# A change to a kernel

A Trainium2 kernel in raw Bass. Each change is traced through the code before it is run; then its result is given, and at the end why.

## The inputs

From the reference program:

~~~python
D_MODEL = 1024
BATCH = 1
SEQ = 512
DEPTH = 2
DEC_BATCH = 8
DEC_SEQ = 4
PAST_LEN = 2048
PAGE_SIZE = 128
SSM_GROUP = 16
N_GROUPS = D_MODEL // SSM_GROUP
SSM_STATE = 64
HEAD_DIM = 64
N_HEADS = D_MODEL // HEAD_DIM
N_KV_HEADS = 4
Q_PER_KV = N_HEADS // N_KV_HEADS
WINDOW = 128
NUM_BUCKETS = 32
MAX_DISTANCE = 128
D_FF = ((8 * D_MODEL // 3 + 127) // 128) * 128
CONV_WIDTH = 3
PLE_DIM = 256
N_A_LAYERS = DEPTH // 2
N_B_LAYERS = DEPTH - N_A_LAYERS
EPS = 1e-6
kernel_name = 'yoco_s5_swa_sink_convffn_step'
~~~

The reference program's inputs, by name, type and shape:

~~~text
x_prompt: float32 [1, 512, 1024]
x_sample: float32 [8, 4, 1024]
state_ssm_re: float32 [1, 8, 64, 64]
state_ssm_im: float32 [1, 8, 64, 64]
state_ffn_conv: float32 [2, 8, 2, 5632]
cache_k_win: float32 [8, 128, 4, 64]
cache_v_win: float32 [8, 128, 4, 64]
p_prompt: float32 [2, 1, 512, 256]
p_sample: float32 [2, 8, 4, 256]
g_mix: float32 [2, 1024]
g_ffn: float32 [2, 1024]
g_ple: float32 [2, 1024]
ssm_lam_re: float32 [1, 64, 64]
ssm_lam_im: float32 [1, 64, 64]
ssm_log_dt: float32 [1, 64]
ssm_b_re: float32 [1, 64, 64, 16]
ssm_b_im: float32 [1, 64, 64, 16]
ssm_c_re: float32 [1, 64, 16, 64]
ssm_c_im: float32 [1, 64, 16, 64]
ssm_d: float32 [1, 1024]
w_glu: float32 [1, 1024, 2048]
b_glu: float32 [1, 2048]
g_kv: float32 [1024]
w_k: float32 [1024, 256]
w_v: float32 [1024, 256]
k_norm: float32 [64]
w_q: float32 [1, 1024, 1024]
q_norm: float32 [1, 64]
sinks: float32 [1, 16]
w_o: float32 [1, 1024, 1024]
rel_bias: float32 [32, 16]
w_up: float32 [2, 1024, 5632]
conv_w: float32 [2, 3, 5632]
conv_b: float32 [2, 5632]
w_down: float32 [2, 2816, 1024]
w_ple_in: float32 [2, 256, 1024]
w_ple_gate: float32 [2, 1024, 1024]
~~~

## The kernel

This version passes the check below. Parts that the changes do not touch are left out, as marked.

~~~python
import math
from contextlib import ExitStack
import numpy as np
import concourse.bass as bass
from concourse import mybir
F32 = mybir.dt.float32
F32R = mybir.dt.float32r
I32 = mybir.dt.int32
ALU = mybir.AluOpType
ACT = mybir.ActivationFunctionType
AX_X = mybir.AxisListType.X
P = 128
D = 1024
KC = D // P
SEQ = 512
NSEQ = 8
STEPS = 4
NTOK = SEQ + NSEQ * STEPS
HT = NTOK // 2
HP = SEQ // 2
# ... lines 21 to 39 left out
NBUCK = 32
MAXD = 128
PLE = 256
SLOT = 11
# ... lines 44 to 54 left out
def constants():
    c = np.zeros((P, C_W), np.float32)
    c[:, C_ID:C_ID + P] = np.eye(P, dtype=np.float32)
    for x in range(BW):
        d = BW - P - 1 - x
        if 0 <= d <= WIN:
            half = NBUCK // 2
            if d < half:
                b = d
            else:
                f = np.log(np.float32(d) / np.float32(half)) / np.float32(math.log(MAXD / half))
                b = min(half + int(np.float32(f) * np.float32(NBUCK - half)), NBUCK - 1)
# ... lines 67 to 82 left out
        self.eng, self.sem, self.base, self.k, self.i, self.per = eng, sem, 0, 0, None, 0
# ... lines 84 to 95 left out
def build(nc, x_prompt, x_sample, state_ssm_re, state_ssm_im, state_ffn_conv, cache_k_win, cache_v_win,
# ... lines 97 to 99 left out
          y_prompt, y_sample, ssm_re_p, ssm_im_p, ssm_re_s, ssm_im_s, conv_p, conv_s,
          k_win_p, v_win_p, k_win_s, v_win_s):
    with ExitStack() as ctx:
        sems = {}
        def shared(name):
# ... lines 105 to 111 left out
                    return "norm_total", int(stage[1]) - 1
                if what == "h":
                    return "residual_added", KC * (int(stage[1]) - 1)
                return "norm_" + what, KC * ("n1", "n2", "n3", "xq", "n4", "n5").index(stage)
            if stage in ("up0", "up1"):
                return "up_" + what, FC * int(stage[2]) * (2 if what in ("tail", "last", "newest", "tap") else 1)
            if stage in ("ple0", "ple1"):
# ... lines 119 to 125 stand in the diff
                sems[name] = ctx.enter_context(nc.semaphore(name))
            return sems[name]
        def before(name):
            return shared(name)[1]
        base = (nc.sbuf_base + 31) // 32 * 32
        room = (nc.sbuf_usable_end - base) // 32 * 32
        ctx.enter_context(nc.sbuf_tensor("arena", [P, room // 4 - 8], F32))
# ... lines 133 to 141 left out
        H = perm("H", [P, KC, NTOK])
        n_at = perm.at
        NH = perm("NH", [P, KC, NTOK], F32R)
        nl_at = perm.at
        NL = perm("NL", [P, KC, NTOK], F32R)
# ... lines 147 to 149 left out
        SPL = perm("SPL", [P, 2, 2, SLOT, P], F32R)
        wk_at = perm.at
        WK = perm("WK", [P, 4, WKW])
        RSTD = perm("RSTD", [P, NTOK])
# ... lines 154 to 162 left out
        NEW = WK[:, 1, 0:NTOK]
        GATE = WK[:, 2, 0:NTOK]
        SG = WK[:, 3, 0:NTOK]
# ... lines 166 to 187 left out
        XS = nc.alloc_sbuf_tensor_at("XS", [P, CH, D], F32, offset=perm.at)
# ... lines 189 to 222 left out
        PTH = ff("PTH", [P, 2, NTOK], F32R)
        PTL = ff("PTL", [P, 2, NTOK], F32R)
        CT = ff("CT", [P, 2 * FC, 18])
        CSP = CT[:, :, 0:2 * NSEQ]
        TT = ff("TT", [P, NTOK])
# ... lines 228 to 231 left out
        YS = yst("YS", [P, 4, D])
        YSS = yst("YSS", [32, D])
        HSMP = yst("HSMP", [P, KC, 32])
# ... lines 235 to 266 left out
        ACC = ctx.enter_context(nc.psum_tensor("ACC", [P, 4, 512], F32))
        SS = ctx.enter_context(nc.psum_tensor("SS", [P, 2, 512], F32))
        MI = ctx.enter_context(nc.psum_tensor("MI", [P, 2, 512], F32))
# ... lines 270 to 283 left out
        def acc(u):
            return ACC[:, 2 * u:2 * u + 2, 0:HT]
# ... lines 286 to 332 left out
        def _(sp):
# ... lines 334 to 370 left out
            def stream(name, parts, begin=0):
                def turn(i, free):
                    for u in range(2):
                        if free:
                            sp.wait_ge(sem("split_done"), i * 2 + (strip_of(name, u) - 1))
                        todo = parts(i, u)
                        for dst, src in todo:
                            sp.dma_start(dst, src).then_inc(LOAD[u], 64 // len(todo))
# ... lines 379 to 447 left out
        def _(pool):
# ... lines 449 to 499 left out
            pool.wait_ge(sem("h_ready"), KC)
            def split(name, i, u, kt, count):
# ... lines 502 to 507 left out
                PIN.tensor_scalar(hi, RAW[:, u, 0:kt, :], 1.0, 1.0, ALU.mult, ALU.mult).then_inc(sem("high_done"), 1)
                pool.wait_ge(sem("high_done"), n + 1)
                PIN.tensor_tensor(lo, RAW[:, u, 0:kt, :], hi.bitcast(F32), ALU.subtract).then_inc(sem("split_done"), 1)
# ... lines 511 to 526 left out
            def scale(g):
                w0, w = span(g)
# ... lines 529 to 533 left out
            for name, n in order:
                kt = {"down": SLOT, "ple": KC + 2}.get(name.rstrip("01"), KC)
# ... lines 536 to 549 left out
        def _(pe):
            mm = nc.tensor.matmul
            tr = nc.tensor.transpose
            def turn(out, in_, rows):
                return tr(out, in_, IDN[0:rows, 0:rows])
# ... lines 555 to 557 left out
            mm(SS[:, 0, 64:96], SEL[:], LD2[:], start=True, stop=True).then_inc(sem("lam_turned"), 1)
            pe.wait_ge(sem("g_in"), 16)
            mm(SS[:, 1, :], SEL[:], G2[:], start=True, stop=True).then_inc(sem("g_made"), 1)
# ... lines 561 to 585 left out
            turn(ACC[:, 0, 0:V_N], VECS[:], V_N).then_inc(sem("vec_made"), 1)
# ... lines 587 to 610 left out
            def turn_b(f):
                pe.wait_ge(sem("pc_ready"), f // 4 + 1)
                pe.wait_ge(sem("uz_done"), len(XG))
                for x in range(2):
                    if f:
                        pe.wait_ge(sem("bt_done"), 2 * f + x - 1)
# ... lines 617 to 620 left out
                    last.then_inc(sem("bt_made"), 1)
# ... lines 622 to 635 left out
            def inputs(f):
                pe.wait_ge(sem("bt_done"), 2 * f + 2)
                if f:
                    pe.wait_ge(sem("v_taken"), f)
                    pe.wait_ge(sem("vsm_done"), f)
# ... lines 641 to 650 left out
            def outputs(f):
# ... lines 652 to 662 left out
                pe.wait_ge(sem("h_ready"), f + 1)
# ... lines 664 to 670 left out
                last.then_inc(sem("y_made"), 1)
            def turn_z(f):
                pe.wait_ge(sem("y_taken"), f + 1)
                if f >= 2:
                    pe.wait_ge(sem("z_split"), f - 1)
# ... lines 676 to 679 left out
                last.then_inc(sem("z_turned"), 1)
# ... lines 681 to 703 left out
            def strip(name, i, u, per=2):
                pe.wait_ge(sem("split_done"), i * per + (strip_of(name, u) + 1))
            def glu(i, between=(None, None)):
                for u in range(2):
# ... lines 708 to 711 left out
                    product(u, acc(u), KC, 0, ZH, ZL, True, True).then_inc(sem("strip_done"), 1)
            pe.wait_ge(sem("v_taken"), KC)
            pe.wait_ge(sem("vsm_done"), KC)
# ... lines 715 to 717 left out
            product(0, acc(0), 2, KC - 2, ZH, ZL, False, True, w0=KC - 2, ready="z_split").then_inc(sem("strip_done"), 1)
# ... lines 719 to 726 left out
            product(1, acc(1), KC, 0, ZH, ZL, True, True).then_inc(sem("strip_done"), 1)
# ... lines 728 to 731 left out
            mm(MI[0:16, 0, 0:BW], RB[:], OHB[:], start=True, stop=True).then_inc(sem("rb_made"), 1)
            with pe.Fori(2, KC - 1) as i:
                glu(i)
            def turn_past(l):
# ... lines 736 to 739 left out
                for c in range(2 * FC):
                    turn(MI[:, c // FC, 16 * (c % FC):16 * (c % FC) + 16], CST[:, P * c:P * c + P], 16)
                for c in range(2):
                    last = turn(MI[:, c, 16 * FC:16 * FC + 32], PST[0:32, 4, P * c:P * c + P], 32)
                last.then_inc(sem("cs_turned%d" % l), 1)
            def turn_ple(l):
                pe.wait_ge(sem("cs_done%d" % l), 1 + before("cs_done%d" % l))
                pe.wait_ge(sem("cs_low%d" % l), 1 + before("cs_low%d" % l))
                for c in range(2):
                    for b in range(4):
                        last = turn(MI[:, c, P * b:P * b + P], PST[:, b, P * c:P * c + P], P)
                last.then_inc(sem("p_made%d" % l), 1)
            glu(KC - 1, between=(turn_past, turn_ple))
            def up(l):
                name, norm = "up%d" % l, "n%d" % (1 + 3 * l)
                def one(i, s_, u, ready=None):
                    strip(name, i, u)
                    return product(u, up_acc(s_, u), KC, 0, NH, NL, True, True, ready=ready).then_inc(sem("strip_done"), 1)
# ... lines 758 to 760 left out
                one(0, 0, 0, norm + "_split")
# ... lines 762 to 764 left out
                one(0, 0, 1)
                pe.wait_ge(sem(norm + "_root"), 1 + before(norm + "_root"))
                one(1, 1, 0)
                pe.wait_ge(sem("p_done%d" % l), 1 + before("p_done%d" % l))
                one(1, 1, 1)
                with pe.Fori(1, FC // 2) as j:
                    for s_ in range(2):
                        pe.wait_ge(sem(name + "_low"), j * 2 + (s_ - 1) + before(name + "_low"))
                        one(j * 2 + s_, s_, 0)
                        pe.wait_ge(sem(name + "_prod"), j * 2 + (s_ - 1) + before(name + "_prod"))
                        one(j * 2 + s_, s_, 1)
            def down(l):
                name, norm, upn = "down%d" % l, "n%d" % (2 + 3 * l), "up%d" % l
                def turn_last(g):
# ... lines 779 to 783 left out
                    for c in range(4):
                        last = turn(MI[0:18, g % 2, P * c:P * c + P], CT[:, 4 * g + c, :], P)
                    last.then_inc(sem("ct_made%d" % l), 1)
                def one(i, v, first=False, start=False, groups=((), ())):
                    for u in range(2):
                        pe.wait_ge(sem("split_done"), i * 4 + (strip_of(name, 2 * v + u) + 1))
                        if u == 0 and not start:
                            pe.wait_ge(sem(norm + "_h"), i * 2 + (v - 1) + before(norm + "_h"))
                        last = product(u, acc(v), SLOT, SLOT * u, AH, AL, u == 0, u == 1,
                                       ready=upn + "_low" if first else None)
                        last.then_inc(sem("strip_done"), 1)
                        for g in groups[u]:
                            turn_last(g)
                pe.wait_ge(sem(upn + "_low"), FC - 1 + before(upn + "_low"))
                one(0, 0, True, True, groups=((0, 1), (2, 3)))
                one(0, 1, False, True, groups=((4, 5), (6, 7)))
                one(1, 0, groups=((8, 9), (10,)))
                one(1, 1)
                with pe.Fori(2, KC // 2) as i:
                    one(i, 0)
                    one(i, 1)
            def ple(l):
                name, norm = "ple%d" % l, "n%d" % (3 + 3 * l)
                def one(i, u, ready=None, start=False):
                    strip(name, i, u)
                    if not start:
                        pe.wait_ge(sem(norm + "_h"), i * 2 + (u - 1) + before(norm + "_h"))
                    product(u, acc(u), KC, 0, NH, NL, True, True, ready=ready)
                    if ready:
                        total("n%d" % (2 + 3 * l))
                        pe.wait_ge(sem("ct_done%d" % l), FC // 2 + before("ct_done%d" % l))
                    else:
                        pe.wait_ge(sem(name + "_in"), i * 2 + u + before(name + "_in"))
                    product(u, MI[:, :, 0:HT], 2, 0, PTH, PTL, True, True, w0=KC).then_inc(sem("strip_done"), 1)
# ... lines 818 to 823 stand in the diff
                        pe.wait_ge(sem("y_done"), m)
                    for b in range(4):
                        at_ = HT * (b // 2) + P * (b % 2)
                        last = turn(SS[:, u, P * b:P * b + P], (SQ, TT[:])[u][:, at_:at_ + P], P)
# ... lines 828 to 834 stand in the diff
                    one(i, 1)
# ... lines 836 to 845 stand in the diff
            pe.wait_ge(sem("n3_h"), KC - 1 + before("n3_h"))
            def head_sums(n):
                pe.wait_ge(sem("head_sq"), n + 1)
                for h in range(2):
                    last = mm(SS[:, h, 0:HT], BONES[:], SQ[:, HT * h:HT * h + HT], start=True, stop=True)
                last.then_inc(sem("head_summed"), 1)
            def turn_values(c):
# ... lines 853 to 857 left out
                for b in range(4):
                    last = turn(MI[:, 0, P * b:P * b + P], VT[:, c, block_at(b):block_at(b) + P], P)
                last.then_inc(sem("tok_made"), 1)
            def turn_samples():
                pe.wait_ge(sem("tok_done"), 2)
                pe.wait_ge(sem("head_done"), KC + 2)
                for c in range(2):
                    turn(MI[0:32, 0, P * c:P * c + P], KN[:, c, SEQ:NTOK], P)
                    last = turn(MI[0:32, 0, 256 + P * c:256 + P * c + P], VTS[:, c, :], P)
                last.then_inc(sem("tok_made"), 1)
            def turn_keys():
                pe.wait_ge(sem("tok_done"), 3)
                for c in range(2):
                    last = turn(MI[:, 0, P * c:P * c + P], KN[:, c, SEQ - P:SEQ], P)
                last.then_inc(sem("tok_made"), 1)
            def turn_cache(hf):
# ... lines 874 to 876 left out
                for p2 in range(2):
                    for b in range(4):
                        last = turn(MI[:, p2, P * b:P * b + P], KCS[:, b, P * p2:P * p2 + P], P)
                last.then_inc(sem("kct_made"), 1)
            for s in range(KC):
# ... lines 882 to 884 left out
                product(s % 2, acc(s % 2), KC, 0, XQH, XQL, True, True,
# ... lines 886 to 892 left out
            for s in range(3):
                pe.wait_ge(sem("split_done"), strip_of("kv", s) + 1)
                pe.wait_ge(sem("kvq_taken"), s + KC - 1)
                product(s % 2, acc(s % 2), KC, 0, NH, NL, True, True,
# ... lines 897 to 899 left out
            S = ACC[:].rearrange("p (g a) (b n) -> p g (a b) n", g=2, b=2)
            def scores(g):
                if g >= 2:
                    pe.wait_ge(sem("att_max"), 4 * (g - 1))
                if units[g] is None:
                    pe.wait_ge(sem("smp_placed"), 1)
                    for p2 in range(2):
                        for b in range(NSEQ):
                            for a in range(2):
                                rows = head_rows(a)
                                mm(S[:, g % 2, 2 * a + p2, 0:P], QM[rows, p2, b, :], KCT[rows, p2, b, :],
                                   start=b == 0, stop=b == NSEQ - 1, skip_group_check=True)
                        for a in range(2):
                            rows = head_rows(a)
                            last = mm(S[:, g % 2, 2 * a + p2, P:P + 32], QC[rows, p2, :], KN[rows, p2, SEQ:NTOK],
                                      start=True, stop=True, skip_group_check=True)
                else:
                    p2, r0, n = units[g]
                    k0, tok = span(g)[0], block_at(n)
                    for j in range(2):
                        for a in range(2):
                            rows = head_rows(a)
                            last = mm(S[:, g % 2, 2 * a + j, k0:2 * P], QN[rows, 4 * p2 + r0 + j, tok:tok + P],
                                      KN[rows, p2, P * (n - 1) + k0:P * (n + 1)], start=True, stop=True, skip_group_check=True)
                last.then_inc(sem("att_scored"), 1)
            def turn_probs(g):
# ... lines 926 to 928 left out
                for kb in range(span(g)[0] // P, 2):
                    for j in range(4):
                        n = 32 if units[g] is None and kb else P
                        last = turn(MI[0:n, kb, P * j:P * j + P], probs(g)[:, j, P * kb:P * kb + n], P)
# ... lines 933 to 969 left out
            product(1, acc(1), 6, 2, NH, NL, False, True, w0=2).then_inc(sem("strip_done"), 1)
# ... lines 971 to 984 left out
            def wo(i, u):
                strip("wo", i, u)
                pe.wait_ge(sem("n4_h"), i * 2 + (u - 1) + before("n4_h"))
                product(u, acc(u), KC, 0, XQH, XQL, True, True).then_inc(sem("strip_done"), 1)
# ... lines 989 to 996 left out
            product(0, acc(0), 2, 6, XQH, XQL, False, True, w0=6).then_inc(sem("strip_done"), 1)
            product(1, acc(1), 6, 2, XQH, XQL, False, True, w0=2).then_inc(sem("strip_done"), 1)
# ... lines 999 to 1009 left out
        def _(act):
            chain = Chain(act, sem("act_chain"))
            A = nc.scalar.activation
            def copy(out, in_, **kw):
                return A(out, in_, ACT.Copy, **kw)
# ... lines 1015 to 1017 left out
            def square(name, m, src, first=False):
# ... lines 1019 to 1021 left out
                A(SQ, src, ACT.Square).then_inc(sem(name + "_sq"), 1)
            def high_square(name, m, g0, dst, first=False):
# ... lines 1024 to 1027 left out
                A(dst[:, m, :], H[:, m, :], ACT.Copy, scale=gain).then_inc(sem(name + "_high"), 1)
                A(SQ, H[:, m, :], ACT.Square).then_inc(sem(name + "_sq"), 1)
            def root(name):
# ... lines 1031 to 1034 left out
                A(halves(RSTD[:]), SS[:, :, 0:HT], ACT.Sqrt, bias=EPSB[:], scale=1.0 / D).then_inc(sem(name + "_root"), 1)
            def high(name, of, g0, dst):
                with act.Fori(0, KC) as i:
                    act.wait_ge(sem(of + "_h"), i + 1 + before(of + "_h"))
                    A(dst[:, i, :], H[:, i, :], ACT.Copy, scale=VEC[:, bass.ds(i + g0, 1)]).then_inc(sem(name + "_high"), 1)
# ... lines 1040 to 1052 left out
            copy(GS[:], SS[:, 1, :]).then_inc(sem("g_copied"), 1)
# ... lines 1054 to 1056 left out
            for j in range(CH):
# ... lines 1058 to 1060 left out
                A(junk, XS[0:NC_, j, :], ACT.Square, accum_out=SSQ[0:NC_, j:j + 1]).then_inc(sem("x_squared"), 1)
            act.wait_ge(sem("ones_set"), 1)
            act.wait_ge(sem("x_squared"), CH)
            A(RST[0:NC_, :], SSQ[0:NC_, :], ACT.Sqrt, bias=EPSB[0:NC_, :], scale=1.0 / D).then_inc(sem("rs_root"), 1)
            for r in range(2):
                act.wait_ge(sem("c_made"), r + 1)
                copy(CA[:, r, :, 0, :], ACC[:, r, :].rearrange("p (q c) -> p q c", c=CG), scale=1.0 - 2.0 * r).then_inc(sem("c_turned"), 1)
# ... lines 1068 to 1081 left out
            for g, (h, b0, n) in enumerate(XG):
# ... lines 1083 to 1089 left out
                copy(UZ[:, b0:b0 + n, :].rearrange("p b c -> p (b c)"), MI[:, g % 2, 0:NC_ * n]).then_inc(sem("uz_done"), 1)
            act.wait_ge(sem("vec_made"), 1)
            copy(VEC[:], ACC[:, 0, 0:V_N]).then_inc(sem("vec_done"), 1)
            act.wait_ge(sem("cp_made"), 1)
            copy(CP[:].rearrange("p l v c -> p (l v c)"), ACC[:, 1, 0:352]).then_inc(sem("vec_done"), 1)
# ... lines 1095 to 1103 left out
            def turned_b(f):
                for x in range(2):
                    act.wait_ge(sem("bt_made"), 2 * f + x + 1)
                    q0 = FQ * f + 2 * x
                    copy(PC[:, q0:q0 + 2].rearrange("p q r j c -> p (q r j c)"), MI[:, x, :]).then_inc(sem("bt_done"), 1)
            def kernels(h, src):
# ... lines 1110 to 1113 left out
                copy(KKE[:, :, CH - 1:, :], src.rearrange("p (f t c) -> p f t c", f=KC // 2, c=CG)).then_inc(sem("kk_taken"), 1)
# ... lines 1115 to 1125 left out
            def samples(f):
# ... lines 1127 to 1130 left out
                last.then_inc(sem("vsm_done"), 1)
                if f >= 2:
                    act.wait_ge(sem("y_made"), f - 1)
# ... lines 1134 to 1136 left out
            def high_z(f):
                act.wait_ge(sem("z_turned"), f + 1)
# ... lines 1139 to 1144 left out
                last.then_inc(sem("z_high"), 1)
            def gelu(f):
                act.wait_ge(sem("y_made"), f + 1)
                copy(FS[:, :, FQ * f:FQ * f + FQ], HSV[:, f % 2, :, :, NU_])
                if f:
                    act.wait_ge(sem("z_turned"), f)
# ... lines 1151 to 1178 left out
            copy(VSO[:].rearrange("p r h n -> p (r h n)"), MI[:, 0, :]).then_inc(sem("fs_out"), 1)
# ... lines 1180 to 1193 left out
            def gate(i):
                act.wait_ge(sem("strip_done"), i * 2 + 1)
                act.wait_ge(sem("glu_taken1"), i)
                A(halves(SG), acc(0), ACT.Sigmoid, bias=VEC[:, bass.ds(i + (V_BGLU + KC), 1)]).then_inc(sem("glu_taken0"), 1)
            act.wait_ge(sem("strip_done"), 1)
            act.wait_ge(sem("z_split"), KC)
            A(halves(SG), acc(0), ACT.Sigmoid, bias=VEC[:, V_BGLU + KC:V_BGLU + KC + 1]).then_inc(sem("glu_taken0"), 1)
# ... lines 1201 to 1203 left out
            copy(RBR[:], MI[0:16, 0, 0:BW]).then_inc(sem("rb_done"), 1)
# ... lines 1205 to 1223 left out
            def up(l):
                name, n0, norm = "up%d" % l, first["up%d" % l], "n%d" % (1 + 3 * l)
                root(norm)
                def past(i, u):
                    copy(WK[:, u, 2 + SEQ:EXT].rearrange("p (b s) -> p b s", s=6)[:, :, 0:2],
                         CSP[:, i + FC * u, :].rearrange("p (b s) -> p b s", s=2)).then_inc(sem(name + "_last"), 1)
                def taps(i, s_, u):
# ... lines 1231 to 1233 left out
                    copy(up_conv(s_, u), E[:, 2:2 + CONV], scale=CP[:, l, 3, bass.ds(ch, 1)]).then_inc(sem(name + "_newest"), 1)
                    copy(CT[:, ch, :].rearrange("p (j s) -> p j s", s=2),
                         E[:, TAIL0:TAIL0 + 54].rearrange("p (j s) -> p j s", s=6)[:, :, 0:2]).then_inc(sem(name + "_tail"), 1)
                def body(i, s_, end=False):
                    taps(i, s_, 0)
                    act.wait_ge(sem(name + "_cg"), i + 1 + before(name + "_cg"))
                    A(WK[:, 2, 0:CONV], up_conv(s_, 0), ACT.Silu, bias=CP[:, l, 0, bass.ds(i, 1)]).then_inc(sem(name + "_silu"), 1)
# ... lines 1241 to 1244 left out
                    copy(halves(AH[:, i, :]), up_acc(s_, 0)).then_inc(sem(name + "_high"), 1)
# ... lines 1246 to 1249 left out
                with act.Fori(0, FC // 2 - 1) as j:
# ... lines 1251 to 1254 left out
            def down(l):
                norm, g0 = "n%d" % (2 + 3 * l), V_GPLE + KC * l
                def take_last(g):
# ... lines 1258 to 1262 left out
                    copy(CTO[:, b, :], MI[0:18, b, :]).then_inc(sem("ct_done%d" % l), 1)
# ... lines 1264 to 1267 left out
                def high_square(m):
# ... lines 1269 to 1271 left out
                    A(NH[:, m, :], H[:, m, :], ACT.Copy, scale=gain).then_inc(sem(norm + "_high"), 1)
                    A(SQ, H[:, m, :], ACT.Square).then_inc(sem(norm + "_sq"), 1)
# ... lines 1274 to 1281 left out
                with act.Fori(2, KC) as i:
# ... lines 1283 to 1285 left out
            def ple(l):
                name, norm, nxt, n0 = "ple%d" % l, "n%d" % (2 + 3 * l), "n%d" % (3 + 3 * l), first["ple%d" % l]
                root(norm)
                def one(m, start=False):
                    act.wait_ge(sem(name + "_raw"), m + 1 + before(name + "_raw"))
                    if not start:
                        act.wait_ge(sem(name + "_in"), m + before(name + "_in"))
                def sig(m, u):
                    A(SG, GATE, ACT.Sigmoid).then_inc(sem(name + "_sig"), 1)
                def take_result(m, u):
                    act.wait_ge(sem("y_turned"), m + 1)
                    cols = slice(P * m, P * m + P) if isinstance(m, int) else bass.ds(m * P, P)
                    copy(YS[:, :, cols], SS[:, u, :].rearrange("p (b n) -> p b n", b=4)).then_inc(sem("y_done"), 1)
                def send(i):
                    act.wait_ge(sem("y_done"), i * 2 + 2)
                    cols = slice(2 * P * i, 2 * P * i + 2 * P) if isinstance(i, int) else bass.ds(i * 2 * P, 2 * P)
                    act.dma_start(y_prompt[0].rearrange("(b p) n -> p b n", p=P)[:, :, cols], YS[:, :, cols]).then_inc(sem("y_out"), 16)
                if l == 0:
                    for m in range(KC):
                        if m:
                            high_square(nxt, m - 1, V_GMIX + KC, XQH, m == 1)
                        one(m, m == 0)
                        sig(m, m % 2)
                        act.dma_start(BIAS[COPIES * m:COPIES * m + COPIES],
                                      window(0, 16, COPIES * m, COPIES, 256).rearrange("h t s -> t h s")).then_inc(sem("bias_in"), 16)
                else:
                    one(0, True)
                    sig(0, 0)
# ... lines 1314 to 1331 stand in the diff
            act.dma_start(BM[:], consts[:, C_BM:C_BM + 32 + RQ]).then_inc(sem("snk_in"), 16)
            with nc.allow_non_contiguous_dma(reason="a few small vectors"):
                act.dma_start(SNK[:], sinks.to_broadcast([P, 16])).then_inc(sem("snk_in"), 16)
            def load_cache(hf):
                act.dma_start(KCS[:], cache_k_win[4 * hf:4 * hf + 4].rearrange("b s k d -> s b (k d)")).then_inc(sem("kc_in"), 16)
            def take_cache(hf):
                act.wait_ge(sem("kct_made"), hf + 1)
                copy(KCT[:, :, 4 * hf:4 * hf + 4, :].rearrange("p c b n -> p c (b n)"), MI[:]).then_inc(sem("kct_done"), 1)
# ... lines 1340 to 1343 left out
            high("xq", "n3", V_GKV, NH)
            act.dma_start(VCS[:], cache_v_win.rearrange("b s k d -> s b (k d)")).then_inc(sem("vc_in"), 16)
            def head_square(n):
# ... lines 1347 to 1349 left out
                A(SQ, src, ACT.Square).then_inc(sem("head_sq"), 1)
            def head_root(n):
# ... lines 1352 to 1354 left out
                A(halves(SG), SS[:, :, 0:HT], ACT.Sqrt, bias=EPSB[:], scale=1.0 / HD).then_inc(sem("head_root"), 1)
# ... lines 1356 to 1369 left out
            def take_values(c):
                act.wait_ge(sem("tok_made"), c + 1)
                copy(VTOK[:, :, P * c:P * c + P], MI[:, 0, :].rearrange("p (b n) -> p b n", b=4)).then_inc(sem("tok_done"), 1)
            def take_samples():
                act.wait_ge(sem("tok_made"), 3)
                copy(KVS[:].rearrange("p a n -> p (a n)"), MI[0:32, 0, :]).then_inc(sem("tok_done"), 1)
            def take_keys():
                act.wait_ge(sem("tok_made"), 4)
                copy(KTP[:], MI[:, 0, 0:256]).then_inc(sem("tok_done"), 1)
            take_values(0)
            head_root(KC + 1)
            def exps(g):
                w0, w = span(g)
                act.wait_ge(sem("att_neg"), g + 1)
                for j in range(4):
                    A(probs(g)[:, j, w0:w], probs(g)[:, j, w0:w], ACT.Exp, bias=SM[:, g % 3, 1, j:j + 1],
                      accum_out=SM[:, g % 3, 2, j:j + 1])
                A(SM[:, g % 3, 3, :], SM[:, g % 3, 3, :], ACT.Exp).then_inc(sem("att_exp"), 1)
            def take_turned(g):
# ... lines 1389 to 1391 left out
                if units[g] is None:
                    copy(PTR[:, g % 2, 0, :], MI[:, 0, :])
                    copy(PTR[0:32, g % 2, 1, :], MI[0:32, 1, :]).then_inc(sem("att_pt"), 1)
                else:
                    kb = span(g)[0] // P
                    copy(PTR[:, g % 2, kb:2, :], MI[:, kb:2, :]).then_inc(sem("att_pt"), 1)
# ... lines 1398 to 1407 left out
            load_ffn(1)
            high_square("n4", 0, V_GFFN + KC, NH, True)
            with act.Fori(1, KC - 2) as i:
                high_square("n4", i, V_GFFN + KC, NH)
            take_small(1)
            for m in (KC - 2, KC - 1):
                high_square("n4", m, V_GFFN + KC, NH)
# ... lines 1415 to 1425 stand in the diff
            chain = Chain(dve, sem("dve_chain"))
            link = chain.link
            T = nc.vector.tensor_tensor
            TS = nc.vector.tensor_scalar
            cp = nc.vector.tensor_copy
            def STT(out, in0, scalar, in1, op0, op1):
                return nc.vector.scalar_tensor_tensor(out=out, in0=in0, scalar=scalar, in1=in1, op0=op0, op1=op1)
# ... lines 1433 to 1438 left out
            cp(PR[:, LR:LR + 2, :].rearrange("p a q -> p (a q)"), SS[:, 0, 0:64])
            cp(pr(X0), SS[:, 0, 64:96]).then_inc(sem("lam_taken"), 1)
# ... lines 1441 to 1608 left out
            def scan(f):
# ... lines 1610 to 1612 left out
                dve.wait_ge(sem("vsm_done"), f + 1)
# ... lines 1614 to 1618 left out
                last.then_inc(sem("v_taken"), 1)
                dve.wait_ge(sem("v_taken"), f + 1)
# ... lines 1621 to 1632 left out
                T(HSV[:, par, 1, :, NSEQ + 1:NU_ + 1], V[:, 1], T2[:, 0], A_).then_inc(sem("h_ready"), 1)
                dve.wait_ge(sem("h_ready"), f + 1)
            def rest(f):
                dve.wait_ge(sem("z_high"), f + 1)
# ... lines 1637 to 1644 left out
                last.then_inc(sem("z_split"), 1)
# ... lines 1646 to 1664 left out
            def glu(i):
# ... lines 1666 to 1668 left out
                STT(halves(NEW), acc(1), bias, halves(SG), A_, M_).then_inc(sem("glu_taken1"), 1)
                dve.wait_ge(sem("glu_taken1"), i + 1)
                T(H[:, i, :], H[:, i, :], NEW, A_).then_inc(sem("n1_h"), 1)
# ... lines 1672 to 1690 left out
            def low(name, m, g0, hi, lo):
                dve.wait_ge(sem(name + "_high"), m + 1 + before(name + "_high"))
                gain = VEC[:, g0 + m:g0 + m + 1] if isinstance(m, int) else VEC[:, bass.ds(m + g0, 1)]
                STT(lo[:, m, :], H[:, m, :], gain, hi[:, m, :].bitcast(F32), M_, S_).then_inc(sem(name + "_split"), 1)
# ... lines 1695 to 1701 left out
            low("n1", KC - 1, V_GFFN, NH, NL)
            def up(l):
# ... lines 1704 to 1710 left out
                def conv(i, s_, u):
# ... lines 1712 to 1714 left out
                    T(E[:, 2:2 + SEQ].rearrange("p (h t) -> p h t", h=2), a[:, :, 0:HP], halves(RSTD[:])[:, :, 0:HP], M_)
                    T(E[:, 2 + SEQ:EXT].rearrange("p (h b s) -> p h b s", h=2, s=6)[:, :, :, 2:6],
                      a[:, :, HP:HT].rearrange("p h (b t) -> p h b t", t=STEPS),
                      halves(RSTD[:])[:, :, HP:HT].rearrange("p h (b t) -> p h b t", t=STEPS), M_).then_inc(sem(what), 1)
# ... lines 1719 to 1722 left out
                def body(i, s_):
# ... lines 1724 to 1728 left out
                    STT(out[:, :, 0:HP], C[:, 0:SEQ].rearrange("p (h t) -> p h t", h=2), bias,
# ... lines 1730 to 1732 left out
                    STT(out[:, :, HP:HT].rearrange("p h (b t) -> p h b t", t=STEPS), smp(up_conv2(s_)), bias,
# ... lines 1734 to 1739 left out
                with dve.Fori(0, FC // 2) as j:
                    body(j * 2, 0)
                    body(j * 2 + 1, 1)
            def add_chunks(stage, norm, per, g0=None):
                def two(i):
                    for u in range(2):
                        dve.wait_ge(sem("strip_done"), i * (2 * per) + (first[stage] + per * (u + 1)))
                        T(halves(H[:, i * 2 + u, :]), acc(u), halves(H[:, i * 2 + u, :]), A_).then_inc(sem(norm + "_h"), 1)
                        if g0 is not None:
                            dve.wait_ge(sem(norm + "_h"), i * 2 + (u + 1) + before(norm + "_h"))
                            low(norm, i * 2 + u, g0, NH, NL)
# ... lines 1751 to 1753 left out
                with dve.Fori(0, KC // 2 - 1) as i:
# ... lines 1755 to 1758 left out
            def ple(l):
# ... lines 1760 to 1762 left out
                def one(i, u):
                    m = i * 2 + u
                    dve.wait_ge(sem("strip_done"), m + (n0 + 1))
                    T(halves(GATE), acc(u), halves(RSTD[:]), M_).then_inc(sem(name + "_raw"), 1)
                    dve.wait_ge(sem(name + "_sig"), m + 1 + before(name + "_sig"))
                    T(halves(NEW), MI[:, :, 0:HT], halves(SG), M_).then_inc(sem(name + "_in"), 1)
                    dve.wait_ge(sem(name + "_in"), m + 1 + before(name + "_in"))
                    if l == 0:
                        T(H[:, m, :], H[:, m, :], NEW, A_).then_inc(sem(nxt + "_h"), 1)
                    else:
                        T((SQ, TT[:])[u], H[:, m, :], NEW, A_)
                        T(HSMP[:, m, :].rearrange("p (h t) -> p h t", h=2), halves(H[:, m, :])[:, :, HP:HT],
                          halves(NEW)[:, :, HP:HT], A_).then_inc(sem(nxt + "_h"), 1)
                    dve.wait_ge(sem(nxt + "_h"), m + 1 + before(nxt + "_h"))
                if l == 0:
                    link(nc.vector.memset(SQS[:], 0.0))
                with dve.Fori(0, KC // 2 - 1) as i:
                    for u in range(2):
                        one(i, u)
                        if l == 0:
                            low(nxt, i * 2 + u, V_GMIX + KC, XQH, XQL)
                            add_squares(nxt, i * 2 + u)
                one(KC // 2 - 1, 0)
# ... lines 1786 to 1792 stand in the diff
            add_chunks("down0", "n2", 2, V_GPLE)
            ple(0)
            add_squares("n3", KC - 1)
            reciprocal_root("n3")
            link(TS(VEC[:, V_QN:V_QN + 1], VEC[:, V_QN:V_QN + 1], HD ** -0.5, None, M_))
            def head(n):
                dve.wait_ge(sem("head_root"), n + 1)
                link(nc.vector.reciprocal(SG, SG))
                row, g = (QN[:, n, :], V_QN) if n < KC else (KN[:, n - KC, :], V_KN)
                STT(row, row, VEC[:, g:g + 1], SG, M_, M_).then_inc(sem("head_done"), 1)
# ... lines 1803 to 1813 left out
            def evict(s):
# ... lines 1815 to 1817 left out
                a, rs, c = acc(s % 2), halves(RSTD[:]), (s - KC) // 2
                if s < KC:
                    last = T(halves(QN[:, s, :]), a, rs, M_)
                elif s % 2 == 0:
                    T(KN[:, c, 0:SEQ].rearrange("p (h t) -> p h t", h=2), a[:, :, 0:HP], rs[:, :, 0:HP], M_)
                    last = T(KN[:, c, SEQ:NTOK].rearrange("p (h t) -> p h t", h=2), a[:, :, HP:HT], rs[:, :, HP:HT], M_)
                else:
                    T(halves(VT[:, c, :]), a, rs, M_)
                    last = T(VTS[:, c, :].rearrange("p (h t) -> p h t", h=2), a[:, :, HP:HT], rs[:, :, HP:HT], M_)
                last.then_inc(sem("kvq_taken"), 1)
            for s in range(KC + 2):
# ... lines 1829 to 1831 left out
                if 1 <= s <= 4:
                    for m in (2 * s - 2, 2 * s - 1):
                        low("xq", m, V_GKV, NH, NL)
# ... lines 1835 to 1837 left out
            S = ACC[:].rearrange("p (g a) (b n) -> p g (a b) n", g=2, b=2)
            def slots(x):
                return x.rearrange("p (a j) -> p a j", a=2)
            def maxima(g):
                w0, w = span(g)
# ... lines 1843 to 1846 left out
                for j in range(4):
                    if units[g] is None:
                        bias = SBI[:, 2 * (j % 2) + j // 2, :]
                    else:
                        p2, r0, n = units[g]
                        bias = BIAS[:, 4 * (2 * p2 + j // 2) + r0 + j % 2, w0:w]
                    nc.vector.tensor_tensor_reduce(out=probs(g)[:, j, w0:w], in0=S[:, g % 2, j, w0:w], in1=bias, scale=1.0,
# ... lines 1854 to 1867 left out
            def rest(g):
                dve.wait_ge(sem("att_out"), g + 1)
                for where, src in outputs_of(g, SS):
# ... lines 1871 to 1873 left out
                for where, src in outputs_of(g, SS):
# ... lines 1875 to 1914 left out
~~~

## The check

Each version is built for the chip and then run in the instruction-level simulator with its race detector on. The run must end, and the outputs must be finite and agree with the reference within bounds. A version can fail by a data race, a semaphore race, a deadlock, NaN or inf, wrong values, a read of memory that it has not written, or a refusal by the build. The simulator fills memory that was never written with NaN and refuses most reads of bytes that still belong to an earlier tile.

## Change 1, to the kernel above

~~~diff
--- before.py
+++ after.py
@@ -119,7 +119,12 @@
                 return "ple_" + what, KC * int(stage[3])
             if name[:-1] in ("cst_in", "ct_done", "ct_made", "cs_turned", "cs_done", "p_made", "p_high", "p_done", "cs_low"):
                 return name[:-1], {"cst_in": 48, "ct_done": FC // 2, "ct_made": FC // 2}.get(name[:-1], 1) * int(name[-1])
+            if name in HALF_SEMS:
+                return HALF_SEMS[name]
             return name, 0
+        HALF_SEMS = {"half_done": ("y_made", KC), "half_turned": ("z_turned", KC), "smp_turned": ("bt_made", 2 * KC),
+                     "half_raw": ("v_taken", KC), "half_in": ("h_ready", KC), "half_h": ("z_split", KC),
+                     "half_sig": ("bt_done", 2 * KC), "half_out": ("vsm_done", KC), "smp_out": ("z_high", KC)}
         def sem(name):
             name, _ = shared(name)
             if name not in sems:
@@ -818,6 +823,12 @@
                 pe.wait_ge(sem("n%d_h" % (2 + 3 * l)), KC - 1 + before("n%d_h" % (2 + 3 * l)))
                 one(0, 0, "n%d_split" % (2 + 3 * l), True)
                 one(0, 1, None, True)
+                def half_product(out, kt, w0, xh, xl, h):
+                    for k in range(kt):
+                        for n, (w, x) in enumerate(((0, xh), (0, xl), (1, xh))):
+                            last = mm(out, SPL[:, 1, w, w0 + k, :], x[:, k, HT * h:HT * h + HT],
+                                      start=k == 0 and n == 0, stop=k == kt - 1 and n == 2)
+                    return last
                 def turn_result(m, u, first=False):
                     pe.wait_ge(sem("n6_h"), m + 1 + before("n6_h"))
                     if not first:
@@ -828,7 +839,7 @@
                     last.then_inc(sem("y_turned"), 1)
                 if l == 1:
                     turn_result(0, 0, True)
-                with pe.Fori(1, KC // 2) as i:
+                with pe.Fori(1, KC // 2 - l) as i:
                     one(i, 0)
                     if l == 1:
                         turn_result(i * 2 - 1, 1)
@@ -836,10 +847,28 @@
                     if l == 1:
                         turn_result(i * 2, 0)
                 if l == 1:
-                    turn_result(KC - 1, 1)
-                    for m in range(KC):
+                    one(KC // 2 - 1, 0)
+                    turn_result(KC - 3, 1)
+                    strip(name, KC // 2 - 1, 1)
+                    pe.wait_ge(sem("n6_h"), KC - 2 + before("n6_h"))
+                    for h in range(2):
+                        half_product(acc(1)[:, h, :], KC, 0, NH, NL, h)
+                        if h == 0:
+                            pe.wait_ge(sem(name + "_in"), KC - 1 + before(name + "_in"))
+                        half_product(MI[:, h, 0:HT], 2, KC, PTH, PTL, h).then_inc(sem("half_done"), 1)
+                        if h == 0:
+                            turn_result(KC - 2, 0)
+                    for m in range(KC - 1):
                         last = turn(ACC[0:32, m // 4, P * (m % 4):P * (m % 4) + P], HSMP[:, m, :], P)
-                    last.then_inc(sem("y_turned"), 1)
+                        if m == 3:
+                            last.then_inc(sem("smp_turned"), 1)
+                    for h in range(2):
+                        pe.wait_ge(sem("half_h"), h + 1 + before("half_h"))
+                        for b in range(2):
+                            last = turn(SS[:, 1, 2 * P * h + P * b:2 * P * h + P * b + P], TT[:, HT * h + P * b:HT * h + P * b + P], P)
+                        last.then_inc(sem("half_turned"), 1)
+                    m = KC - 1
+                    turn(ACC[0:32, m // 4, P * (m % 4):P * (m % 4) + P], HSMP[:, m, :], P).then_inc(sem("smp_turned"), 1)
             up(0)
             down(0)
             ple(0)
@@ -1314,18 +1343,36 @@
                     one(1)
                     sig(1, 1)
                     take_result(0, 0)
-                    with act.Fori(1, KC // 2) as i:
+                    with act.Fori(1, KC // 2 - 1) as i:
                         for u in range(2):
                             one(i * 2 + u)
                             sig(i * 2 + u, u)
                             take_result(i * 2 + (u - 1), 1 - u)
                             if u == 0:
                                 send(i - 1)
+                    one(KC - 2)
+                    sig(KC - 2, 0)
+                    take_result(KC - 3, 1)
+                    send(KC // 2 - 2)
+                    for h in range(2):
+                        act.wait_ge(sem("half_raw"), h + 1 + before("half_raw"))
+                        if h == 0:
+                            act.wait_ge(sem(name + "_in"), KC - 1 + before(name + "_in"))
+                        A(SG[:, HT * h:HT * h + HT], GATE[:, HT * h:HT * h + HT], ACT.Sigmoid).then_inc(sem("half_sig"), 1)
+                        if h == 0:
+                            take_result(KC - 2, 0)
                 if l == 0:
                     high_square(nxt, KC - 1, V_GMIX + KC, XQH)
                 else:
-                    take_result(KC - 1, 1)
-                    send(KC // 2 - 1)
+                    act.wait_ge(sem("smp_turned"), 1 + before("smp_turned"))
+                    copy(YSS[:, 0:512], ACC[0:32, 0, :]).then_inc(sem("smp_out"), 1)
+                    act.wait_ge(sem("y_done"), KC - 1)
+                    for h in range(2):
+                        act.wait_ge(sem("half_turned"), h + 1 + before("half_turned"))
+                        copy(YS[:, 2 * h:2 * h + 2, D - P:D], SS[:, 1, 2 * P * h:2 * P * h + 2 * P].rearrange("p (b n) -> p b n", b=2)).then_inc(sem("half_out"), 1)
+                        act.wait_ge(sem("half_out"), h + 1 + before("half_out"))
+                        act.dma_start(y_prompt[0].rearrange("(b p) n -> p b n", p=P)[:, 2 * h:2 * h + 2, D - 2 * P:D],
+                                      YS[:, 2 * h:2 * h + 2, D - 2 * P:D]).then_inc(sem("y_out"), 16)
             act.wait_ge(sem("rows_out"), 16)
             up(0)
             down(0)
@@ -1415,11 +1462,11 @@
             up(1)
             down(1)
             ple(1)
-            act.wait_ge(sem("y_turned"), KC + 1)
-            copy(YSS[:].rearrange("p (a n) -> p a n", a=2), ACC[0:32, 0:2, :]).then_inc(sem("y_done"), 1)
-            act.wait_ge(sem("y_done"), KC + 1)
+            act.wait_ge(sem("smp_turned"), 2 + before("smp_turned"))
+            copy(YSS[:, 512:D], ACC[0:32, 1, :]).then_inc(sem("smp_out"), 1)
+            act.wait_ge(sem("smp_out"), 2 + before("smp_out"))
             store(y_sample.rearrange("b t d -> (b t) d"), YSS[:])
-            act.wait_ge(sem("y_out"), 16 * (KC // 2))
+            act.wait_ge(sem("y_out"), 16 * (KC // 2 + 1))
             act.wait_ge(sem("out"), outs[0])
         @block.vector
         def _(dve):
@@ -1786,7 +1833,20 @@
                 if l == 0:
                     low(nxt, KC - 2, V_GMIX + KC, XQH, XQL)
                     add_squares(nxt, KC - 2)
-                one(KC // 2 - 1, 1)
+                if l == 0:
+                    one(KC // 2 - 1, 1)
+                else:
+                    m = KC - 1
+                    for h in range(2):
+                        half = slice(HT * h, HT * h + HT)
+                        dve.wait_ge(sem("half_done"), h + 1 + before("half_done"))
+                        T(GATE[:, half], acc(1)[:, h, :], RSTD[:, half], M_).then_inc(sem("half_raw"), 1)
+                        dve.wait_ge(sem("half_sig"), h + 1 + before("half_sig"))
+                        T(NEW[:, half], MI[:, h, 0:HT], SG[:, half], M_).then_inc(sem("half_in"), 1)
+                        dve.wait_ge(sem("half_in"), h + 1 + before("half_in"))
+                        T(TT[:, half], H[:, m, half], NEW[:, half], A_)
+                        T(HSMP[:, m, 16 * h:16 * h + 16], H[:, m, HT * h + HP:HT * h + HT], NEW[:, HT * h + HP:HT * h + HT],
+                          A_).then_inc(sem("half_h"), 1)
                 if l == 0:
                     low(nxt, KC - 1, V_GMIX + KC, XQH, XQL)
             up(0)
~~~

### Trace

**Step 1. Hunks in order.**
1. `HALF_SEMS` maps nine names onto `y_made`, `z_turned`, `bt_made`, `v_taken`, `h_ready`, `z_split`, `bt_done`, `vsm_done`, `z_high`, with bases KC or 2*KC.
2. PE gains `half_product`, which reads `SPL[:, 1, ...]` and 272-column halves.
3. The PE `Fori` in `ple` ends at `KC // 2 - l`.
4. PE tail: chunk 7 is made in halves into ACC banks 2 and 3 and MI banks 0 and 1. Sample turns go into ACC banks 0 and 1. TT is turned by halves into SS bank 1.
5. ACT `ple` tail: half sigmoids, YSS first half, two YS copies from SS bank 1, two stores.
6. ACT end: YSS second half, and `y_out` waits for 80.
7. DVE: chunk 7 is done in halves through GATE, NEW, TT and HSMP.

**Step 2. Semaphore aliases.** Could an alias mix different incrementing engines or start from the wrong base? `y_made` is incremented by PE once per f, 8 in all, and `half_done` also by PE. `z_turned` and `bt_made` are PE, and `turned_b` waits for `2 * f + x + 1`, so 16 after f=7. `v_taken`, `h_ready` and `z_split` are DVE, as are `half_raw`, `half_in` and `half_h`. `bt_done`, `vsm_done` and `z_high` are ACT, as are `half_sig`, `half_out` and `smp_out`. Passing waits such as `pe.wait_ge(sem("v_taken"), KC)` agree with base 8. The old waits lie far earlier in the program. The bases fit as far as the printed lines show; the full loop bounds of some producers are left out.

**Step 3. PE loop counts for l=1.** `Fori(1, 3)` runs i=1: strips 2 and 3, turns 1 and 2; i=2: strips 4 and 5, turns 3 and 4. Then come `one(3, 0)` (strip 6), `turn_result(5, 1)`, half 0 of chunk 7, `turn_result(6, 0)`, half 1. ACT does `one(2)` to `one(5)` with results 1 to 4, then `one(6)`, result 5, `send(2)`, the half 0 sigmoid, result 6, the half 1 sigmoid. The `y_turned` need for result 6 is 7, and PE gives it right after `half_done` 1, before half 1. DVE needs `half_done` 1, gives `half_raw` 1, ACT gives `half_sig` 1. No cycle appears. `y_done` ends at 7, and `act.wait_ge(sem("y_done"), KC - 1)` asks for 7.

**Step 4. ACC banks 2 and 3, MI.** May half 0 overwrite chunk 5's product? `pe.wait_ge(sem("n6_h"), KC - 2 + ...)` needs six updates, so m=5 has been consumed. Chunk 6's MI content is read by the T that gives `_in` number 7, and PE waits for `name + "_in"` at KC-1 before MI bank 0; bank 1 comes later in PE order. While DVE reads ACC bank 2 and MI bank 0, PE writes ACC bank 3 and MI bank 1. The group flags use `start` once per bank and `stop` once, 24 and 6 matmuls. The operands are SPL index 1 with slots 0 to 7 and 8 to 9, as `product(1, ...)` has. These are separate banks throughout.

**Step 5. SG, GATE, NEW, TT.** DVE writes GATE half 0 after waiting for `_sig` 7 in `one(3, 0)`. ACT overwrites SG half 0 only after `_in` 7, the last DVE read of chunk 6's SG. NEW is rewritten after the `n6_h` wait for m=6. TT is still PE's source for chunk 5; that turn precedes the matmul that increments `half_done` on PE, where the Trainium skill's TensorE page says matmuls complete in program order. Each half touches disjoint columns, 0:272 and 272:544. The second HSMP write is 16 columns from `HT * h + 256`, shape [128, 16] on all three operands. The data are right.

**Step 6. Sample turns.** ACC banks 0 and 1 were `acc(0)`, last read for chunk 6. `turn_result(6, 0)` waited for `n6_h` at 7, which also covers HSMP row 6. m=0 to 3 fill bank 0 and then `smp_turned` 1 fires; m=4 to 6 go to bank 1 while ACT copies bank 0. m=7 goes last into bank 1, after `half_h` 2, and ACT reads bank 1 only at `smp_turned` 2. The banks are kept apart here.

**Step 7. SS bank 1 by halves.** Is the older content gone? `turn_result(6, 0)` waits for `y_done` at 6, so result 5 has been read from bank 1. Then PE runs, for h=0, two turns into `SS[:, 1, 0:256]` and increments `half_turned`. For h=1 its only wait is `half_h` 2, then it writes `SS[:, 1, 256:512]`. ACT meanwhile, on `half_turned` 1, runs `copy(YS[:, 0:2, ...], SS[:, 1, 0:256])`.

What orders that read against PE's h=1 write? `half_h` 2 comes from DVE after `half_sig` 2. ACT issues that sigmoid before the YSS copy and before the half 0 YS copy. So `half_h` 2 says nothing about the copy. `half_out` 1 marks the copy's end, but only ACT waits for it. PE's m=7 turn does not wait for it either. The two accesses are unordered.

The bytes are disjoint, but each row is 2 KiB, so both halves lie in one bank, on all 128 partitions. The Trainium skill's PSUM page says a TensorE write against a ScalarE read in one bank and quadrant raises a collision even at disjoint columns, and asks for guards by bank × quadrant.

**Step 8. Can they overlap in time?** After `half_sig` 2 DVE still has the NEW product, the TT add (272 columns) and the HSMP add. ACT has the YSS copy of 512 columns, then the half 0 copy of 256. By the skill's ScalarE figure the first takes about 0.6 µs. DVE's three 1× operations on 272, 272 and 16 columns take about 0.44 µs each for the larger two by `(N+151)/0.96`, plus a smaller third. PE's h=1 turns therefore fall roughly when ACT reads half 0. An overlap is plausible, and no line excludes it.

**Step 9. Stores and the end.** `send` runs for 0, 1 and 2, 48 in all, plus two half stores of 16, so 80 = 16 * (4 + 1). The half stores cover columns 768:1024, where result 6 (`y_done` 7) and `half_out` stand before them. YSS is stored after `smp_out` 2. The missing `strip_done` of the last strip has lost its one printed waiter, `one(3, 1)` on DVE; the lines of the splitter that wait on it are left out, but no later strip follows.

**Step 10. Weighing.** Counts, values and progress hold. The one fault is SS bank 1: PE's half 1 turn against ACT's half 0 copy, with no semaphore between them. It is missing on every schedule, though only a check that goes by bank, not by byte, would report it. The forecast is a PSUM bank conflict; a pass remains possible if disjoint columns are accepted or the timings miss each other.

Verdict before the run: it fails with a data race (chance of passing: 40 in 100).

### Result

The version failed with a data race.

~~~text
PsumBankConflict: PSUM bank conflict (core 0): PE WRITE(SS) and the earlier Activation READ(SS) both use PSUM bank 5, partitions 0-31, and nothing orders them: the earlier instruction is Activation instruction #911 and engine PE is only synchronized with Activation instructions through #909.
Prior Instruction I-8867 : ACT Activation wait:S[z_turned]>=9 out=[dt.float32@YS_114_set+896:[[4096, 128], [1024, 2], [1, 128]]] in=[dt.float32@SS_set+512:[[1024, 128], [1, 256]], 0, 1, 0] func=ActivationFunctionType.Copy  update:S[vsm_done]++1
Current Instruction I-7459 :  PE Matmult wait:S[z_split]>=10 out=[dt.float32@SS_set+768:[[1024, 128], [1, 128]]] in=[dt.float32@IDN_58_set:[[128, 128], [1, 128]], dt.float32@TT_112_set+272:[[544, 128], [1, 128]]] start_tensor_calc=True stop_tensor_calc=True is_transpose=True tile_size=(128, 128) tile_position=(0, 0) 
~~~

## Trying a fix

Step 7 found this. Bank 5 is SS bank 1; Activation #911 is the half 0 YS copy, and PE's half 1 turn waits only for `z_split` 10, `half_h` 2. PE must also await `half_out` 1, `vsm_done` 9; this leaves the layout alone.

~~~diff
--- before.py
+++ after.py
@@ -865,4 +865,6 @@
                     for h in range(2):
                         pe.wait_ge(sem("half_h"), h + 1 + before("half_h"))
+                        if h:
+                            pe.wait_ge(sem("half_out"), h + before("half_out"))
                         for b in range(2):
                             last = turn(SS[:, 1, 2 * P * h + P * b:2 * P * h + P * b + P], TT[:, HT * h + P * b:HT * h + P * b + P], P)
~~~

The new wait puts the half 0 copy before every half 1 turn into SS bank 1. That copy needs `smp_turned` 1, `y_done` 7 and `half_turned` 1, all caused by work that PE has already issued, so no cycle forms. The second `half_out` follows `half_turned` 2 and thus the wait. The remaining risks are a `vsm_done` base other than 8, or a fault in the final stores that the first one hid; both look small. Chance of passing: 91 in 100.

The patched version passed the check.

The run confirms that one wait for `half_out` 1 is enough for this check; the patched version was not run on a chip. The patch cures the fault: the half 0 copy now precedes PE's half 1 turn. It gives up the overlap of that turn with the `YSS` copy and the half 0 copy. Half 1 could instead be turned into SS bank 0, which is free after `y_done` 7, and copied from there.

## Why change 1 failed

PSUM must be guarded by bank × quadrant, not by column: the skill's PSUM page sets this rule, and the check applies it. Before the change `turn_result` alternated `SS[:, u, ...]` and, unless first, waited for `y_done` at m, so ACT had taken every earlier result. On a chip, the page reports `PSUM_COLLISION` and wrong read data when the two overlap; the failing version was not run on a chip.

The trace in hindsight. The forecast was right, and step 7 decided it. Step 10 is false in "a pass remains possible if disjoint columns are accepted or the timings miss each other": the message objects because "nothing orders them", so a lucky timing gives no pass, and it refused columns that are disjoint. The timing estimate of step 8 (about 0.6 µs against about 0.44 µs each) recounts correctly but bears only on a chip. Steps 2 and 9 rested partly on left-out lines; the patched version keeps those aliases and the missing last `strip_done`, and its pass supports both in the simulator.

To carry over. When one PSUM transfer is split into parts that one engine writes while another reads, check that the two accesses use different banks or different 32-partition quadrants, or that the later one waits for the earlier one's completion. Disjoint columns do not separate them, and a wait on a third engine covers only the reader's work that precedes the increment it depends on.
